# A change to a kernel

A Trainium2 kernel in Tile for eight cores. Each change is traced through the code before it is run; then its result is given, and at the end why.

## The inputs

From the reference program:

~~~python
D_MODEL = 1024
BATCH = 1
SEQ = 2048
DEPTH = 1
N_MEM = 256
RMS_EPS = 1e-6
RG_HEADS = 8
RG_HEAD_DIM = 64
RG_W = RG_HEADS * RG_HEAD_DIM
CONV_WIDTH = 4
LRU_C = 8.0
DA_HEADS = 4
DA_HEAD_DIM = 64
DA_V_DIM = 2 * DA_HEAD_DIM
DA_W = DA_HEADS * DA_V_DIM
LAYER_INDEX = 1
LAMBDA_INIT = 0.8 - 0.6 * math.exp(-0.3 * (LAYER_INDEX - 1))
Q_BLOCK = 128
XA_HEADS = 4
XA_HEAD_DIM = 128
XA_W = XA_HEADS * XA_HEAD_DIM
D_MIX = RG_W + DA_W + XA_W
IN_SPLITS = [RG_W, RG_W,
             DA_HEADS * 2 * DA_HEAD_DIM, DA_HEADS * 2 * DA_HEAD_DIM,
             DA_W, DA_W,
             XA_W, XA_W]
D_IN = sum(IN_SPLITS)
kernel_name = "hymba_style_rglru_diffattn_memxattn_layer"
_first_inputs = setup_float32
_narrow_inputs = setup_float32
~~~

The reference program's inputs, by name, type and shape, before any split over the cores:

~~~text
x: bfloat16 [1, 2048, 1024]
mem: bfloat16 [1, 256, 1024]
g_pre: bfloat16 [1024]
g_mem: bfloat16 [1024]
w_in: bfloat16 [1024, 4096]
w_mem_kv: bfloat16 [1024, 1024]
conv_w: bfloat16 [4, 512]
conv_b: bfloat16 [512]
w_rg_a: bfloat16 [8, 64, 64]
b_rg_a: bfloat16 [512]
w_rg_x: bfloat16 [8, 64, 64]
b_rg_x: bfloat16 [512]
lru_lambda: bfloat16 [512]
lambda_q1: bfloat16 [64]
lambda_k1: bfloat16 [64]
lambda_q2: bfloat16 [64]
lambda_k2: bfloat16 [64]
g_subln: bfloat16 [128]
w_out: bfloat16 [1536, 1024]
g_post: bfloat16 [1024]
~~~

## The kernel

This version passes the check below.

~~~python
import math
import ml_dtypes
import numpy as np
from concourse import bass, mybir
from concourse.replica_groups import get_cc_xor_peer_info
F32 = mybir.dt.float32
BF = mybir.dt.bfloat16
I32 = mybir.dt.int32
AF = mybir.ActivationFunctionType
OP = mybir.AluOpType
AX = mybir.AxisListType
ET = mybir.EngineType
POOL = ET.Pool
LAMBDA_INIT = 0.8 - 0.6 * math.exp(-0.3 * 0)
EPS = 1e-6
RGX, RGG, DQ, DK, DV, DG, XQ, XG = range(8)
SAFE_PROD = (8.0 * 60.0) ** 2
NEG = -1e30
def input_shard_spec():
    return {}
def kernel(tc, ins, outs):
    from contextlib import ExitStack
    nc = tc.nc
    out = outs[0]
    x, mem = ins["x"], ins["mem"]
    sp, act, dve, pe, pool = nc.sync, nc.scalar, nc.vector, nc.tensor, nc.gpsimd
    pid = nc.partition_id()
    h = pid // 2
    j = pid % 2
    ident_np = np.eye(128, dtype=np.float32)
    tri_np = np.triu(np.ones((128, 128), dtype=np.float32))
    neg_np = (1.0 - np.tril(np.ones((128, 128), dtype=np.float32))) * NEG
    cbf = nc.inline_tensor(np.concatenate([ident_np, tri_np, neg_np], axis=1).astype(ml_dtypes.bfloat16), name="cbf_tab")
    jt = np.zeros((8, 128, 4), dtype=np.float32)
    for r in range(8):
        jt[r, :, 0] = r % 2
        jt[r, :, 1] = 1 - r % 2
        jt[r, :, 2] = (1 - r % 2) * NEG
    jtab = nc.inline_tensor(jt, name="j_tab")
    with ExitStack() as es:
        big = es.enter_context(tc.sbuf_pool(name="big", bufs=1))
        wk = es.enter_context(tc.sbuf_pool(name="wk", bufs=2))
        def T(shape, dt, name):
            return big.tile(shape, dt, name=name)
        k_par = [T([128, 1024], BF, f"k_par{m}") for m in range(2)]
        v_par = T([128, 8, 130], BF, "v_par")
        tail_par = T([128, 8, 4], BF, "tail_par")
        carr = T([128, 2, 20], F32, "carr")
        yRA = T([128, 2, 4, 2, 128], BF, "yRA")
        yRD = [T([128, 4, 128], BF, f"yRD{c}") for c in range(2)]
        G = [T([128, 8, 1024], BF, f"G{c}") for c in range(2)]
        consts = T([128, 384], BF, "consts")
        ident, tri, negm = consts[:, 0:128], consts[:, 128:256], consts[:, 256:384]
        jv = T([128, 4], F32, "jv")
        w = T([128, 8, 8, 128], BF, "w")
        wkv = T([128, 8, 2, 128], BF, "wkv")
        wo = T([128, 12, 1024], BF, "wo")
        prow_g = T([16, 128], BF, "prow_g")
        prow = T([16, 128], BF, "prow")
        lamr = T([128, 4, 64], BF, "lamr")
        wga = T([128, 128], BF, "wga")
        wgx = T([128, 128], BF, "wgx")
        gpost = T([128, 1024], BF, "gpost")
        xres = T([128, 2, 1024], BF, "xres")
        early_cm = tc.sbuf_pool(name="early", bufs=1)
        early = early_cm.__enter__()
        xn = early.tile([128, 8, 1024], BF, name="xn")
        memn = T([128, 2, 1024], BF, "memn")
        xv = x[0].rearrange("(i j p) d -> p j i d", j=2, p=128)
        wv = ins["w_in"].rearrange("(k p) (g h f) -> p k h g f", p=128, g=8, h=4)
        def load_x(q):
            sp.dma_start(out=xn[:, 2 * q : 2 * q + 2, :], in_=xv[:, bass.ds(j, 1), 2 * q : 2 * q + 2, :].rearrange("p a i d -> p (a i) d"))
        def load_w(g):
            sp.dma_start(out=w[:, :, g, :], in_=wv[:, :, bass.ds(h, 1), g, :].rearrange("p k a f -> p k (a f)"))
        act.dma_start(out=consts[:], in_=cbf[:, :])
        act.dma_start(out=prow_g[0:8, :], in_=ins["g_pre"].rearrange("(k p) -> k p", p=128))
        act.dma_start(out=prow_g[8:16, :], in_=ins["g_mem"].rearrange("(k p) -> k p", p=128))
        wkvv = ins["w_mem_kv"].rearrange("(k p) (g h f) -> p k h g f", p=128, g=2, h=4)
        load_x(0)
        load_x(1)
        load_x(2)
        load_w(RGX)
        load_x(3)
        for g in (DK, DV, DQ):
            load_w(g)
        sp.dma_start(out=memn[:], in_=mem[0].rearrange("(b p) d -> p b d", p=128))
        for g in range(2):
            sp.dma_start(out=wkv[:, :, g, :], in_=wkvv[:, :, bass.ds(h, 1), g, :].rearrange("p k a f -> p k (a f)"))
        for g in (XQ, RGG, DG, XG):
            load_w(g)
        wov = ins["w_out"].rearrange("(k p) d -> p k d", p=128)
        xr = x[0].rearrange("(c h j p) d -> p c h j d", c=2, h=4, j=2)
        def load_wo(k):
            pool.memset(wo[0:1, k, 0:1], 0.0)
            sp.dma_start(out=wo[:, k : k + 2, :], in_=wov[:, k : k + 2, :])
        def load_post():
            pool.memset(gpost[0:1, 0:1], 0.0)
            sp.dma_start(out=gpost[:], in_=ins["g_post"].rearrange("(a f) -> a f", a=1).broadcast_to([128, 1024]))
            for c in range(2):
                sp.dma_start(out=xres[:, c, :], in_=xr[:, c, bass.ds(h, 1), bass.ds(j, 1), :].rearrange("p a b d -> p (a b d)"))
        pool.dma_start(out=jv[:], in_=jtab[bass.ds(pid, 1), :, :].rearrange("a p f -> (a p) f"))
        pool.memset(prow[:], 0.0)
        pool.dma_start(out=prow[0:4, :], in_=ins["conv_w"][:, bass.ds(h * 128, 128)])
        for n, nm in enumerate(["conv_b", "b_rg_a", "b_rg_x", "lru_lambda"]):
            pool.dma_start(out=prow[4 + n : 5 + n, :], in_=ins[nm].rearrange("(a f) -> a f", a=1)[:, bass.ds(h * 128, 128)])
        pool.dma_start(out=prow[8:9, :], in_=ins["g_subln"].rearrange("(a f) -> a f", a=1))
        pool.memset(wga[:], 0.0)
        pool.memset(wgx[:], 0.0)
        for t, nm in ((wga, "w_rg_a"), (wgx, "w_rg_x")):
            for e in range(2):
                pool.dma_start(out=t[64 * e : 64 * e + 64, 64 * e : 64 * e + 64], in_=ins[nm][bass.ds(h * 2 + e, 1), :, :].rearrange("a p f -> (a p) f"))
        for n, nm in enumerate(["lambda_q1", "lambda_k1", "lambda_q2", "lambda_k2"]):
            pool.dma_start(out=lamr[:, n, :], in_=ins[nm].rearrange("(a f) -> a f", a=1).broadcast_to([128, 64]))
        eps_c = T([128, 1], F32, "eps_c")
        dve.memset(eps_c[:], EPS)
        c16 = T([128, 1], F32, "c16")
        dve.memset(c16[:], 0.0625)
        ind = T([128, 4], BF, "ind")
        dve.memset(ind[:], 0.0)
        dve.memset(ind[0:64, 0:1], 1.0)
        dve.memset(ind[64:128, 1:2], 1.0)
        dve.memset(ind[:, 2:3], 0.5 ** 0.5)
        ones3 = T([3, 1], BF, "ones3")
        dve.memset(ones3[:], 1.0)
        psS = es.enter_context(tc.psum_pool(name="psS", bufs=4))
        psO = es.enter_context(tc.psum_pool(name="psO", bufs=1))
        def stile(dt=F32, n=512):
            return psS.tile([128, n], dt, name="s_ps", tag="s")
        hnT = T([128, 8, 1024], BF, "hnT")
        memT = T([128, 8, 256], BF, "memT")
        k_own = [T([128, 1024], BF, f"k_own{m}") for m in range(2)]
        v_own = T([128, 8, 130], BF, "v_own")
        tail_own = T([128, 8, 4], BF, "tail_own")
        qz = [T([128, 1024], BF, f"qz{m}") for m in range(2)]
        xqT = T([128, 1024], BF, "xqT")
        kmT = T([128, 256], BF, "kmT")
        vm = T([128, 2, 130], BF, "vm")
        sg = {g: T([128, 1024], BF, f"sg{g}") for g in (RGG, DG, XG)}
        rgx = T([128, 8, 132], BF, "rgx")
        yA = T([128, 2, 4, 2, 128], BF, "yA")
        yD = [T([128, 4, 128], BF, f"yD{c}") for c in range(2)]
        pool.memset(v_own[:, :, 128:130], 1.0)
        pool.memset(vm[:, :, 128:130], 1.0)
        for m in range(2):
            oh = slice(64 - 64 * m, 128 - 64 * m)
            for t in (k_own[m], k_par[m]):
                pool.memset(t[oh, :], 0.0)
                pool.memset(t[64 - 64 * m : 65 - 64 * m, :], 1.0)
        ss = T([128, 16], F32, "ss")
        rst = T([128, 16], F32, "rst")
        pG = T([128, 16], F32, "pG")
        gpre, gmem = pG[:, 0:8], pG[:, 8:16]
        def blk(t, b0, n, f=128):
            return t.rearrange("p (b f) -> p b f", f=f)[:, b0 : b0 + n, :]
        def rsqrt_mean(o, s, n):
            act.activation(o, s, AF.Ln, scale=1.0 / n, bias=eps_c[:])
            act.activation(o, o, AF.Exp, scale=-0.5)
        def norm_stats(src, blks, base, late=False):
            hb = []
            for n, b in enumerate(blks):
                sq = wk.tile([128, 1024], BF, name="sqk", tag="sqk")
                col = ss[:, base + b : base + b + 1]
                if n % 2:
                    dve.scalar_tensor_tensor(sq[:], src[:, b, :], 1.0, src[:, b, :], OP.mult, OP.mult, accum_out=col)
                else:
                    act.activation(sq[:], src[:, b, :], AF.Square, accum_out=col)
                if n % 2:
                    rsqrt_mean(rst[:, base + b - 1 : base + b + 1], ss[:, base + b - 1 : base + b + 1], 1024)
                    for bb in (b - 1, b):
                        t = src[:, bb, :] if late else early.tile([128, 1024], BF, name="hn", tag="hn", bufs=4)
                        dve.tensor_scalar(t if late else t[:], src[:, bb, :], rst[:, base + bb : base + bb + 1], None, OP.mult)
                        hb.append(t)
            return hb
        def norm_tr(hb, dstT, g, col0):
            W = len(hb) * 128
            for dk in range(8):
                ps = stile(BF, 1024)
                for b, t in enumerate(hb):
                    pe.transpose(ps[:, b * 128 : b * 128 + 128], t[:, dk * 128 : dk * 128 + 128], ident)
                o = dstT[:, dk, col0 : col0 + W]
                if dk % 2:
                    act.activation(o, ps[:, 0:W], AF.Copy, scale=g[:, dk : dk + 1])
                else:
                    dve.tensor_scalar(o, ps[:, 0:W], g[:, dk : dk + 1], None, OP.mult)
        def projT(g, hf):
            ps = stile()
            for dk in range(8):
                pe.matmul(ps[:], w[:, dk, g, :], hnT[:, dk, hf * 512 : hf * 512 + 512], start=dk == 0, stop=dk == 7)
            return ps
        def gate_half(g, hf):
            ps = projT(g, hf)
            th = wk.tile([128, 512], BF, name="th", tag="th")
            act.activation(th[:], ps[:], AF.Tanh, scale=0.5)
            dve.scalar_tensor_tensor(sg[g][:, hf * 512 : hf * 512 + 512], th[:], 1.0, ps[:], OP.add, OP.mult)
        def gate(g):
            for hf in range(2):
                gate_half(g, hf)
        def proj_k(hf):
            cs = slice(hf * 512, hf * 512 + 512)
            ps = projT(DK, hf)
            act.copy(k_own[0][0:64, cs], ps[0:64, :])
            dve.tensor_copy(k_own[1][64:128, cs], ps[64:128, :])
        def proj_v(hf):
            ps = stile()
            for b in range(4):
                for dk in range(8):
                    pe.matmul(ps[:, b * 128 : b * 128 + 128], hnT[:, dk, (4 * hf + b) * 128 : (4 * hf + b) * 128 + 128], w[:, dk, DV, :], start=dk == 0, stop=dk == 7)
            dve.tensor_copy(v_own[:, 4 * hf : 4 * hf + 4, 0:128], blk(ps[:], 0, 4))
        def proj_x(hf):
            ps = projT(RGX, hf)
            act.copy(rgx[:, 4 * hf : 4 * hf + 4, 4:132], blk(ps[:], 0, 4))
            act.copy(tail_own[:, 4 * hf : 4 * hf + 4, :], blk(ps[:], 0, 4)[:, :, 124:128])
        es.enter_context(tc.manual_schedule())
        act.preload_act_table_set("natural_log_exp_and_others")
        pps = stile(BF, 1024)
        pe.transpose(pps[:, 0:16], prow_g[:], ident[0:16, 0:16])
        dve.tensor_copy(pG[:], pps[:, 0:16])
        hb = norm_stats(xn, (0, 1, 2, 3), 0)
        norm_tr(hb, hnT, gpre, 0)
        hb = norm_stats(xn, (4, 5, 6, 7), 0)
        proj_x(0)
        proj_k(0)
        norm_tr(hb, hnT, gpre, 512)
        early_cm.__exit__(None, None, None)
        rgp = es.enter_context(tc.sbuf_pool(name="rgp", bufs=1, reuse_waits="tile"))
        def R(shape, dt, name):
            return rgp.tile(shape, dt, name=name)
        proj_x(1)
        with tc.collective(
            replica_groups=[list(range(8))],
            shared_outs=[k_par[0][:], k_par[1][:], v_par[:], tail_par[:], carr[:], yRA[:], yRD[0][:], yRD[1][:], G[0][:], G[1][:]],
            sems=8,
        ) as cc:
            s_t, s_kv, s_c, s_a, s_y0, s_y1, s_g0, s_g1 = cc.sems
            s_y, s_g = (s_y0, s_y1), (s_g0, s_g1)
            def arms():
                for arm in tc.SwitchCoreId([POOL], n=256):
                    def peer(x, arm=arm):
                        p = get_cc_xor_peer_info(arm.logical, x, node_id_4=arm.node_id_4)
                        return p, bin(p.peer_dma_mask).count("1")
                    yield arm, arm.logical % 8, peer
            def send(p, dst, src, sem):
                cc.remote_dma(dst, src, remote_sem=sem, pid=p.peer_pid, routing_id=p.peer_routing_id, dma_engine_mask=p.peer_dma_mask)
            for arm, me, peer in arms():
                p, n = peer(1)
                send(p, tail_par[:], tail_own[:], s_t)
                cc.wait_inc(s_t, n, acquire=[tail_par[:]])
            for m in range(2):
                pool.memset(qz[m][64 - 64 * m : 128 - 64 * m, :], 0.0)
            proj_k(1)
            pT = T([128, 16], F32, "pT")
            pps = stile(BF, 1024)
            pe.transpose(pps[:, 0:16], prow[:], ident[0:16, 0:16])
            dve.tensor_copy(pT[:], pps[:, 0:16])
            cw = pT[:, 0:4]
            cb, ba, bx, lrl, gsub = (pT[:, 4 + n : 5 + n] for n in range(5))
            drv = T([128, 8], F32, "drv")
            ba2, bx2, m4sp, m512sp, gs4, lamn, m8sp = (drv[:, n : n + 1] for n in range(7))
            dve.tensor_scalar(ba2, ba, 0.5, None, OP.mult)
            dve.tensor_scalar(bx2, bx, 0.5, None, OP.mult)
            tps = T([128, 9, 4], BF, "tps")
            dve.memset(tps[:, 0, :], 0.0)
            dve.tensor_copy(tps[:, 1:9, :], tail_par[:])
            hal = T([128, 8, 4], F32, "hal")
            dve.tensor_scalar(hal[:], tps[:, 0:8, :], jv[:, 1:2], None, OP.mult)
            dve.scalar_tensor_tensor(rgx[:, :, 0:4], tps[:, 1:9, :], jv[:, 0:1], hal[:], OP.mult, OP.add)
            xc = R([128, 8, 128], F32, "xc")
            xcb = R([128, 1024], BF, "xcb")
            dve.tensor_scalar(xc[:], rgx[:, :, 4:132], cw[:, 3:4], cb, OP.mult, OP.add)
            for k in (2, 1, 0):
                o = xc[:] if k else blk(xcb[:], 0, 8)
                dve.scalar_tensor_tensor(o, rgx[:, :, 1 + k : 129 + k], cw[:, k : k + 1], xc[:], OP.mult, OP.add)
            proj_v(0)
            proj_v(1)
            for arm, me, peer in arms():
                p, n = peer(1)
                for m in range(2):
                    hr = slice(64 * m, 64 * m + 64)
                    send(p, k_par[m][hr, :], k_own[m][hr, :], s_kv)
                send(p, v_par[:], v_own[:], s_kv)
            bq = T([128, 8], F32, "bq")
            nk = T([128, 8], F32, "nk")
            def norms2(pair, col):
                sk = wk.tile([128, 1024], BF, name="sqk", tag="sqk")
                for m in range(2):
                    hr = slice(64 * m, 64 * m + 64)
                    pool.tensor_mul(sk[hr, :], pair[m][hr, :], pair[m][hr, :])
                def mm():
                    ps = stile()
                    for b in range(8):
                        pe.matmul(ps[:, 2 * b : 2 * b + 2], sk[:, b * 128 : b * 128 + 128], ind[:, 0:2], start=True, stop=True)
                    dve.tensor_reduce(col, ps[:, 0:16].rearrange("p (b m) -> p m b", m=2), AX.X, OP.max)
                return mm
            def norms1(src, n, col):
                sk = wk.tile([128, 1024], BF, name="sqk", tag="sqk")
                pool.tensor_mul(sk[:, 0 : 128 * n], src, src)
                def mm():
                    ps = stile()
                    for b in range(n):
                        pe.matmul(ps[:, b : b + 1], sk[:, b * 128 : b * 128 + 128], ind[:, 2:3], start=True, stop=True)
                    dve.tensor_reduce(col, ps[:, 0:n], AX.X, OP.max)
                return mm
            cown = T([128, 20], F32, "cown")
            dve.memset(cown[:, 18:20], 0.0)
            mm_k = norms2(k_own, cown[:, 16:18])
            load_wo(0)
            hb = norm_stats(memn, (0, 1), 8, True)
            sp1 = T([128, 4], F32, "sp1")
            dve.tensor_scalar(sp1[:, 2:3], lrl, -1.0, 0.0, OP.mult, OP.max)
            dve.scalar_tensor_tensor(sp1[:, 0:1], sp1[:, 2:3], 2.0, lrl, OP.mult, OP.add)
            act.activation(sp1[:, 1:2], sp1[:, 0:1], AF.Exp, scale=-1.0)
            act.activation(sp1[:, 1:2], sp1[:, 1:2], AF.Ln, bias=1.0)
            dve.tensor_add(sp1[:, 3:4], sp1[:, 1:2], sp1[:, 2:3])
            dve.tensor_scalar(m4sp, sp1[:, 3:4], -4.0, None, OP.mult)
            dve.tensor_scalar(m8sp, sp1[:, 3:4], -8.0, None, OP.mult)
            dve.tensor_scalar(m512sp, sp1[:, 3:4], -512.0, None, OP.mult)
            dve.tensor_scalar(gs4, gsub, 0.5 * (1.0 - LAMBDA_INIT), None, OP.mult)
            lp = T([128, 2, 64], F32, "lp")
            ls = T([128, 2], F32, "ls")
            for n in range(2):
                dve.tensor_mul(lp[:, n, :], lamr[:, 2 * n, :], lamr[:, 2 * n + 1, :])
            dve.tensor_reduce(ls[:], lp[:], AX.X, OP.add)
            act.activation(ls[:], ls[:], AF.Exp)
            dve.tensor_sub(lamn, ls[:, 1:2], ls[:, 0:1])
            dve.tensor_scalar(lamn, lamn, -LAMBDA_INIT, None, OP.add)
            for hf in range(2):
                ps = projT(DQ, hf)
                act.copy(qz[0][0:64, hf * 512 : hf * 512 + 512], ps[0:64, :])
                dve.tensor_copy(qz[1][64:128, hf * 512 : hf * 512 + 512], ps[64:128, :])
            mm_q = norms2(qz, bq[:, 0:2])
            load_wo(2)
            def rg_gate(wg, b2, th):
                for hf in range(2):
                    ps = stile()
                    pe.matmul(ps[:], wg[:], xcb[:, hf * 512 : hf * 512 + 512], start=True, stop=True)
                    act.activation(th[:, hf * 512 : hf * 512 + 512], ps[:], AF.Tanh, scale=0.5, bias=b2)
            thr = R([128, 1024], F32, "thr")
            thi = R([128, 1024], BF, "thi")
            a = R([128, 8, 128], F32, "a")
            a2 = R([128, 1024], F32, "a2")
            u = R([128, 8, 128], F32, "u")
            hs = R([128, 1024], F32, "hs")
            af, uf = a[:].rearrange("p b f -> p (b f)"), u[:].rearrange("p b f -> p (b f)")
            rg_gate(wga, ba2, thr)
            rg_gate(wgx, bx2, thi)
            act.activation(a2[:], thr[:], AF.Exp, scale=m8sp, bias=m8sp)
            act.preload_act_table_set("natural_log_exp_and_others")
            dve.tensor_scalar(a2[:], a2[:], 1.0 - 2.0 ** -24, None, OP.min)
            act.activation(a2[:], a2[:], AF.Ln, scale=-0.0625, bias=c16[:])
            act.activation(a2[:], a2[:], AF.Exp, scale=0.5)
            act.activation(af, thr[:], AF.Exp, scale=m4sp, bias=m4sp)
            dve.tensor_reduce(cown[:, 0:8], blk(thr[:], 0, 8), AX.X, OP.add)
            act.activation(cown[:, 0:8], cown[:, 0:8], AF.Exp, scale=m4sp, bias=m512sp)
            mm_k()
            norm_tr(hb, memT, gmem, 0)
            dve.scalar_tensor_tensor(uf, thi[:], 1.0, xcb[:], OP.add, OP.mult)
            dve.tensor_mul(uf, uf, a2[:])
            a0 = T([128, 8, 1], F32, "a0")
            dve.tensor_copy(a0[:], a[:, :, 0:1])
            dve.memset(a[:, :, 0:1], 0.0)
            dve.tensor_tensor_scan(hs[:], af, uf, 0.0, OP.mult, OP.add)
            dve.tensor_copy(cown[:, 8:16], blk(hs[:], 0, 8)[:, :, 127])
            for hf in range(2):
                ps = projT(XQ, hf)
                act.copy(xqT[:, hf * 512 : hf * 512 + 512], ps[:])
            ps = stile()
            for dk in range(8):
                pe.matmul(ps[:, 0:256], wkv[:, dk, 0, :], memT[:, dk, :], start=dk == 0, stop=dk == 7)
            act.copy(kmT[:], ps[:, 0:256])
            ps = stile()
            for b in range(2):
                for dk in range(8):
                    pe.matmul(ps[:, b * 128 : b * 128 + 128], memT[:, dk, b * 128 : b * 128 + 128], wkv[:, dk, 1, :], start=dk == 0, stop=dk == 7)
            dve.tensor_copy(vm[:, :, 0:128], blk(ps[:], 0, 2))
            mm_q()
            for arm, me, peer in arms():
                tot = 0
                for xx in (0, 1):
                    p, n = peer(xx)
                    send(p, carr[:, me % 2, :], cown[:], s_c)
                    tot += n
                cc.wait_inc(s_kv, 3 * peer(1)[1], acquire=[k_par[0][:], k_par[1][:], v_par[:]])
                cc.wait_inc(s_c, tot, acquire=[carr[:]])
            mm_m = norms1(kmT[:], 2, nk[:, 2:3])
            mm_x = norms1(xqT[:], 8, bq[:, 2:3])
            for k in (8, 10, 4, 6):
                load_wo(k)
            load_post()
            def flag_check():
                dve.tensor_max(nk[:, 0:2], carr[:, 0, 16:18], carr[:, 1, 16:18])
                kqb = T([128, 2, 32], BF, "kqb")
                dve.memset(kqb[:], 0.0)
                dve.tensor_copy(kqb[:, 0, 0:3], nk[:, 0:3])
                dve.tensor_copy(kqb[:, 1, 0:3], bq[:, 0:3])
                tp = stile(BF, 1024)
                for n in range(2):
                    pe.transpose(tp[0:32, n * 128 : n * 128 + 128], kqb[:, n, :], ident)
                kx = T([3, 4], F32, "kx")
                dve.tensor_reduce(kx[:, 0:2], tp[0:3, 0:256].rearrange("p (n f) -> p n f", f=128), AX.X, OP.max)
                dve.tensor_mul(kx[:, 2:3], kx[:, 0:1], kx[:, 1:2])
                kok = T([3, 1], BF, "kok")
                dve.tensor_scalar(kok[:], kx[:, 2:3], SAFE_PROD, None, OP.is_lt)
                ps = stile()
                pe.matmul(ps[0:1, 0:1], ones3[:], kok[:], start=True, stop=True)
                flag = T([1, 1], I32, "flag")
                dve.tensor_copy(flag[:], ps[0:1, 0:1])
                return flag
            def rg_finish():
                cseq = T([128, 2, 8, 2], F32, "cseq")
                for k in range(2):
                    dve.tensor_copy(cseq[:, k, :, :], carr[:, :, 8 * k : 8 * k + 8].rearrange("p j b -> p b j"))
                cst = T([128, 18], F32, "cst")
                dve.memset(cst[:, 0:1], 0.0)
                dve.tensor_tensor_scan(cst[:, 1:17], cseq[:, 0, :, :].rearrange("p b j -> p (b j)"), cseq[:, 1, :, :].rearrange("p b j -> p (b j)"), 0.0, OP.mult, OP.add)
                cin = T([128, 8, 1], F32, "cin")
                cs2 = cst[:].rearrange("p (b j) -> p b j", j=2)
                dve.tensor_scalar(cin[:], cs2[:, 0:8, 0:1], jv[:, 1:2], None, OP.mult)
                dve.scalar_tensor_tensor(cin[:], cs2[:, 0:8, 1:2], jv[:, 0:1], cin[:], OP.mult, OP.add)
                dve.tensor_mul(cin[:], cin[:], a0[:])
                dve.tensor_add(u[:, :, 0:1], u[:, :, 0:1], cin[:])
                dve.tensor_tensor_scan(hs[:], af, uf, 0.0, OP.mult, OP.add)
                for c in range(2):
                    dve.tensor_mul(yA[:, c, :, 0, :], blk(hs[:], 4 * c, 4), blk(sg[RGG][:], 4 * c, 4))
            XS = 128.0 ** -0.5
            def xattn_parts(c, safe=False):
                P = [wk.tile([128, 512], BF, name="P1", tag="P1", bufs=5) for m in range(2)]
                ox = wk.tile([128, 4, 128], BF, name="ox", tag="ox")
                def probs():
                    for m in range(2):
                        ps = stile()
                        pe.matmul(ps[:], kmT[:, m * 128 : m * 128 + 128], xqT[:, c * 512 : c * 512 + 512], start=True, stop=True)
                        act.activation(P[m][:], ps[:], AF.Exp, scale=XS)
                def probs_safe():
                    for q in range(4):
                        ps = stile()
                        pe.matmul(ps[:, 0:256], xqT[:, c * 512 + q * 128 : c * 512 + q * 128 + 128], kmT[:], start=True, stop=True)
                        mx = wk.tile([128, 1], F32, name="mx", tag="mx")
                        dve.tensor_reduce(mx[:], ps[:, 0:256], AX.X, OP.max)
                        dve.tensor_scalar(mx[:], mx[:], -XS, None, OP.mult)
                        pq = wk.tile([128, 256], BF, name="pq", tag="pq")
                        act.activation(pq[:], ps[:, 0:256], AF.Exp, scale=XS, bias=mx[:])
                        pt = stile(BF, 1024)
                        for m in range(2):
                            pe.transpose(pt[:, m * 128 : m * 128 + 128], pq[:, m * 128 : m * 128 + 128], ident)
                        for m in range(2):
                            dve.tensor_copy(P[m][:, q * 128 : q * 128 + 128], pt[:, m * 128 : m * 128 + 128])
                def weighted():
                    for qq in range(2):
                        o = stile()
                        for q in range(2):
                            for m in range(2):
                                pe.matmul(o[:, q * 129 : q * 129 + 129], P[m][:, (2 * qq + q) * 128 : (2 * qq + q) * 128 + 128], vm[:, m, 0:129], start=m == 0, stop=m == 1)
                        rx = wk.tile([128, 2], F32, name="rx", tag="rx")
                        dve.reciprocal(rx[:], o[:, 0:258].rearrange("p (q f) -> p q f", f=129)[:, :, 128])
                        for q in range(2):
                            dve.tensor_scalar(ox[:, 2 * qq + q, :], o[:, q * 129 : q * 129 + 128], rx[:, q : q + 1], None, OP.mult)
                def gated():
                    tp = stile(BF, 1024)
                    for q in range(4):
                        pe.transpose(tp[:, q * 128 : q * 128 + 128], ox[:, q, :], ident)
                    dve.scalar_tensor_tensor(yA[:, c, :, 1, :], blk(tp[:], 0, 4), 0.5, blk(sg[XG][:], 4 * c, 4), OP.mult, OP.mult)
                return (probs_safe if safe else probs), weighted, gated
            gate(RGG)
            mm_m()
            mm_x()
            fin0 = xattn_parts(0)
            fin0[0]()
            gate_half(XG, 0)
            fin0[1]()
            gate_half(XG, 1)
            fin0[2]()
            fin1 = xattn_parts(1)
            fin1[0]()
            rg_finish()
            gate_half(DG, 0)
            fin1[1]()
            flag = flag_check()
            gate_half(DG, 1)
            fin1[2]()
            act.preload_act_table_set("natural_log_exp_and_others")
            fv = nc.values_load(flag[:], engines=[ET.PE, ET.Activation, ET.DVE, ET.SP], min_val=0, max_val=3)
            with tc.If(fv < 3):
                for c in range(2):
                    for f in xattn_parts(c, True):
                        f()
                mcol = T([128, 32], BF, "mcol")
                dve.memset(mcol[:], 0.0)
                for m in range(2):
                    for b in range(8):
                        mx4 = wk.tile([128, 8], F32, name="mx4", tag="mx4")
                        dve.memset(mx4[:], NEG)
                        for s, kk in ((0, k_own[m]), (1, k_par[m])):
                            for g0 in range(0, b + 1, 4):
                                nb = min(4, b + 1 - g0)
                                ps = stile()
                                pe.matmul(ps[:, 0 : nb * 128], qz[m][:, b * 128 : b * 128 + 128], kk[:, g0 * 128 : (g0 + nb) * 128], start=True, stop=True)
                                full = nb if g0 + nb <= b else nb - 1
                                slot = 4 * s + 2 * (g0 // 4)
                                if full:
                                    dve.tensor_reduce(mx4[:, slot : slot + 1], ps[:, 0 : full * 128], AX.X, OP.max)
                                if full < nb:
                                    dg = wk.tile([128, 128], F32, name="dg", tag="dg")
                                    pd = ps[:, full * 128 : full * 128 + 128]
                                    if s == 0:
                                        dve.tensor_add(dg[:], pd, negm)
                                    else:
                                        dve.tensor_scalar(dg[:], pd, jv[:, 2:3], None, OP.add)
                                    dve.tensor_reduce(mx4[:, slot + 1 : slot + 2], dg[:], AX.X, OP.max)
                        mm = wk.tile([128, 1], F32, name="mm", tag="mm")
                        dve.tensor_reduce(mm[:], mx4[:], AX.X, OP.max)
                        dve.tensor_scalar(mcol[:, 8 * m + b : 8 * m + b + 1], mm[:], -1.0, None, OP.mult)
                tp = stile(BF, 1024)
                pe.transpose(tp[0:32, 0:128], mcol[:], ident)
                mrow = T([32, 128], BF, "mrow")
                dve.tensor_copy(mrow[:], tp[0:32, 0:128])
                for m in range(2):
                    for b in range(8):
                        sp.dma_start(out=qz[m][64 - 64 * m : 65 - 64 * m, b * 128 : b * 128 + 128], in_=mrow[8 * m + b : 8 * m + b + 1, :])
            def finalize(c, q, O):
                r = wk.tile([128, 2], F32, name="r", tag="r")
                t = wk.tile([128, 128], F32, name="t", tag="t")
                o = wk.tile([128, 128], F32, name="o", tag="o")
                osq = wk.tile([128, 128], F32, name="osq", tag="osq")
                s1 = wk.tile([128, 2], F32, name="s1", tag="s1")
                ob = wk.tile([128, 128], BF, name="ob", tag="ob")
                def combine():
                    dve.reciprocal(r[:], O[:, 0:258].rearrange("p (q f) -> p q f", f=129)[:, :, 128])
                    dve.tensor_scalar(r[:, 1:2], r[:, 1:2], lamn, None, OP.mult)
                    dve.tensor_scalar(t[:], O[:, 0:128], r[:, 0:1], None, OP.mult)
                    dve.scalar_tensor_tensor(o[:], O[:, 129:257], r[:, 1:2], t[:], OP.mult, OP.add)
                    dve.scalar_tensor_tensor(osq[:], o[:], 1.0, o[:], OP.mult, OP.mult, accum_out=s1[:, 0:1])
                def norm():
                    rsqrt_mean(s1[:, 1:2], s1[:, 0:1], 128)
                    dve.tensor_scalar(ob[:], o[:], s1[:, 1:2], None, OP.mult)
                def gated():
                    tp = stile(BF, 1024)
                    pe.transpose(tp[:, 0:128], ob[:], ident)
                    dve.scalar_tensor_tensor(yD[c][:, q, :], tp[:, 0:128], gs4, sg[DG][:, (4 * c + q) * 128 : (4 * c + q) * 128 + 128], OP.mult, OP.mult)
                return combine, norm, gated
            def scores(c, O, i, s, m):
                off = max(i - 4 * c, 0) * 128
                kk = k_own if s == 0 else k_par
                P = wk.tile([128, 512], BF, name="P1", tag="P1", bufs=5)
                S = stile()
                pe.matmul(S[:, off:512], kk[m][:, i * 128 : i * 128 + 128], qz[m][:, c * 512 + off : c * 512 + 512], start=True, stop=True)
                act.activation(P[:, off:], S[:, off:], AF.Exp, scale=0.125)
                if i >= 4 * c:
                    d = P[:, off : off + 128]
                    if s == 0:
                        dve.tensor_mul(d, d, tri)
                    else:
                        dve.tensor_scalar(d, d, jv[:, 0:1], None, OP.mult)
                return P
            def values(c, O, i, s, m, P):
                v = v_own if s == 0 else v_par
                for q in reversed(range(max(i - 4 * c, 0), 4)):
                    pe.matmul(O[q][:, m * 129 : m * 129 + 129], P[:, q * 128 : q * 128 + 128], v[:, i, 0:129], start=i == 0 and s == 0 and m == 0, stop=i == 4 * c + q and s == 1, skip_group_check=True)
            def dattn(c, after, extra=()):
                O = [psO.tile([128, 512], F32, name=f"o{q}", tag=f"o{q}") for q in range(4)]
                units = [(c, O, i, s, m) for i in range(4 * c + 4) for s in (0, 1) for m in (0, 1)]
                events = [(at, f) for at, f in extra]
                Ps = {}
                AHEAD = 3
                for n in range(len(units) + AHEAD):
                    if n < len(units):
                        Ps[n] = scores(*units[n])
                    for f in [f for at, f in events if at == n]:
                        f()
                    p = n - AHEAD
                    if p >= 0:
                        values(*units[p], Ps.pop(p))
                        _, _, i, s, m = units[p]
                        if s == 1 and m == 1 and i >= 4 * c:
                            q = i - 4 * c
                            cmb, nrm, gtd = finalize(c, q, O[q])
                            cmb()
                            events += [(n + 3, nrm), (n + 6, gtd)]
                            if q == 3:
                                events.append((n + 6, lambda: after(c)))
                return [f for at, f in sorted(((a, n_) for n_, (a, _) in enumerate(events)), key=lambda z: z) for f in [events[f][1]] if at >= len(units) + AHEAD]
            def exchange_A():
                for arm, me, peer in arms():
                    for c in (0, 1):
                        for hx in range(4):
                            p, n = peer(2 * hx)
                            send(p, yRA[:, c, me // 2, :, :], yA[:, c, (me // 2) ^ hx, :, :], s_a)
            def exchange(c):
                for arm, me, peer in arms():
                    tot = sum(peer(2 * hx)[1] for hx in range(4))
                    for hx in range(4):
                        p, n = peer(2 * hx)
                        send(p, yRD[c][:, me // 2, :], yD[c][:, (me // 2) ^ hx, :], s_y[c])
                    if c == 0:
                        cc.wait_inc(s_a, 2 * tot, acquire=[yRA[:]])
                    cc.wait_inc(s_y[c], tot, acquire=[yRD[c][:]])
            def outproj_A(c, hf, ps, types=(0, 1)):
                for t in types:
                    for hh in range(4):
                        pe.matmul(ps[:], yRA[:, c, hh, t, :], wo[:, 8 * t + hh, hf * 512 : hf * 512 + 512], start=t + hh == 0, stop=False)
            def outproj_D(c, hf, ps):
                for hh in range(4):
                    pe.matmul(ps[:], yRD[c][:, hh, :], wo[:, 4 + hh, hf * 512 : hf * 512 + 512], start=False, stop=hh == 3)
            ov = out[0].rearrange("(c r p) d -> p c r d", c=2, r=8)
            class Finish:
                def __init__(self, c):
                    self.c = c
                    self.sy = wk.tile([128, 4], F32, name="sy", tag="sy")
                    self.t1 = wk.tile([128, 1024], BF, name="t1", tag="t1", bufs=1)
                    self.ot = wk.tile([128, 1024], BF, name="ot", tag="ot", bufs=1)
                    self.y = [None, None]
                def square(self, hf, ps):
                    sq = wk.tile([128, 512], BF, name="sq", tag="sq")
                    act.activation(sq[:], ps[:], AF.Square, accum_out=self.sy[:, hf : hf + 1])
                    self.y[hf] = ps
                def spill(self, hf):
                    y = wk.tile([128, 512], F32, name="ysp", tag="ysp")
                    dve.tensor_copy(y[:], self.y[hf][:])
                    self.y[hf] = y
                def scale(self):
                    dve.tensor_add(self.sy[:, 2:3], self.sy[:, 0:1], self.sy[:, 1:2])
                    rsqrt_mean(self.sy[:, 3:4], self.sy[:, 2:3], 1024)
                def emit(self, hf):
                    c, t1, ot = self.c, self.t1, self.ot
                    cs = slice(hf * 512, hf * 512 + 512)
                    dve.scalar_tensor_tensor(t1[:, cs], self.y[hf][:], self.sy[:, 3:4], gpost[:, cs], OP.mult, OP.mult)
                    dve.tensor_add(ot[:, cs], t1[:, cs], xres[:, c, cs])
                def gather(self):
                    c = self.c
                    for arm, me, peer in arms():
                        p, n = peer(me)
                        send(p, G[c][:, me, :], self.ot[:], s_g[c])
                        if me == 0:
                            cc.wait_inc(s_g[c], sum(peer(xx)[1] for xx in range(8)), acquire=[G[c][:]])
                    sp.dma_start(out=ov[:, c, :, :], in_=G[c][:], cond=pid == 0)
            exchange_A()
            rest = dattn(0, exchange)
            f0 = Finish(0)
            cur = {}
            def burst(hf, part):
                if part == 0:
                    cur[hf] = stile()
                ps = cur[hf]
                if part < 2:
                    outproj_A(0, hf, ps, (part,))
                else:
                    outproj_D(0, hf, ps)
            extra = [(2 + 3 * n, f) for n, f in enumerate(rest)]
            B = 13
            for hf in range(2):
                for part in range(3):
                    extra.append((B + 5 * hf + part, lambda hf=hf, part=part: burst(hf, part)))
                extra.append((B + 5 * hf + 3, lambda hf=hf: f0.square(hf, cur[hf])))
                extra.append((B + 5 * hf + 3, lambda hf=hf: f0.spill(hf)))
            extra += [(B + 11, f0.scale), (B + 12, lambda: f0.emit(0)), (B + 13, lambda: f0.emit(1)), (B + 13, f0.gather)]
            rest = dattn(1, exchange, extra)
            pp = [stile() for hf in range(2)]
            rest.pop(0)()
            outproj_A(1, 0, pp[0])
            for f in rest:
                f()
            outproj_A(1, 1, pp[1])
            f1 = Finish(1)
            for hf in range(2):
                outproj_D(1, hf, pp[hf])
                f1.square(hf, pp[hf])
            f1.scale()
            f1.emit(0)
            f1.emit(1)
            f1.gather()
~~~

## The check

Each version is built for the chip and then run in the instruction-level simulator with its race detector on. The run must end, and the outputs must be finite and agree with the reference within bounds. A version can fail by a data race, a semaphore race, a deadlock, NaN or inf, wrong values, a read of memory that it has not written, or a refusal by the build. The simulator fills memory that was never written with NaN and refuses most reads of bytes that still belong to an earlier tile. Tile gives a tile its slot at its first write; tiles of one tag take their slots in the order in which the code first writes them, while other ready work may be reordered; a deadlock over slots is found when the kernel is built.

## Change 1, to the kernel above

~~~diff
--- before.py
+++ after.py
@@ -304,7 +304,24 @@
             dve.memset(cown[:, 18:20], 0.0)
             mm_k = norms2(k_own, cown[:, 16:18])
             load_wo(0)
-            hb = norm_stats(memn, (0, 1), 8, True)
+            for hf in range(2):
+                ps = projT(DQ, hf)
+                act.copy(qz[0][0:64, hf * 512 : hf * 512 + 512], ps[0:64, :])
+                dve.tensor_copy(qz[1][64:128, hf * 512 : hf * 512 + 512], ps[64:128, :])
+            mm_q = norms2(qz, bq[:, 0:2])
+            load_wo(2)
+            def rg_gate(wg, b2, th):
+                for hf in range(2):
+                    ps = stile()
+                    pe.matmul(ps[:], wg[:], xcb[:, hf * 512 : hf * 512 + 512], start=True, stop=True)
+                    act.activation(th[:, hf * 512 : hf * 512 + 512], ps[:], AF.Tanh, scale=0.5, bias=b2)
+            thr = R([128, 1024], F32, "thr")
+            thi = R([128, 1024], BF, "thi")
+            a = R([128, 8, 128], F32, "a")
+            a2 = R([128, 1024], F32, "a2")
+            u = R([128, 8, 128], F32, "u")
+            hs = R([128, 1024], F32, "hs")
+            af, uf = a[:].rearrange("p b f -> p (b f)"), u[:].rearrange("p b f -> p (b f)")
             sp1 = T([128, 4], F32, "sp1")
             dve.tensor_scalar(sp1[:, 2:3], lrl, -1.0, 0.0, OP.mult, OP.max)
             dve.scalar_tensor_tensor(sp1[:, 0:1], sp1[:, 2:3], 2.0, lrl, OP.mult, OP.add)
@@ -323,24 +340,6 @@
             act.activation(ls[:], ls[:], AF.Exp)
             dve.tensor_sub(lamn, ls[:, 1:2], ls[:, 0:1])
             dve.tensor_scalar(lamn, lamn, -LAMBDA_INIT, None, OP.add)
-            for hf in range(2):
-                ps = projT(DQ, hf)
-                act.copy(qz[0][0:64, hf * 512 : hf * 512 + 512], ps[0:64, :])
-                dve.tensor_copy(qz[1][64:128, hf * 512 : hf * 512 + 512], ps[64:128, :])
-            mm_q = norms2(qz, bq[:, 0:2])
-            load_wo(2)
-            def rg_gate(wg, b2, th):
-                for hf in range(2):
-                    ps = stile()
-                    pe.matmul(ps[:], wg[:], xcb[:, hf * 512 : hf * 512 + 512], start=True, stop=True)
-                    act.activation(th[:, hf * 512 : hf * 512 + 512], ps[:], AF.Tanh, scale=0.5, bias=b2)
-            thr = R([128, 1024], F32, "thr")
-            thi = R([128, 1024], BF, "thi")
-            a = R([128, 8, 128], F32, "a")
-            a2 = R([128, 1024], F32, "a2")
-            u = R([128, 8, 128], F32, "u")
-            hs = R([128, 1024], F32, "hs")
-            af, uf = a[:].rearrange("p b f -> p (b f)"), u[:].rearrange("p b f -> p (b f)")
             rg_gate(wga, ba2, thr)
             rg_gate(wgx, bx2, thi)
             act.activation(a2[:], thr[:], AF.Exp, scale=m8sp, bias=m8sp)
@@ -351,6 +350,10 @@
             act.activation(af, thr[:], AF.Exp, scale=m4sp, bias=m4sp)
             dve.tensor_reduce(cown[:, 0:8], blk(thr[:], 0, 8), AX.X, OP.add)
             act.activation(cown[:, 0:8], cown[:, 0:8], AF.Exp, scale=m4sp, bias=m512sp)
+            hb = norm_stats(memn, (0, 1), 8, True)
+            for hf in range(2):
+                ps = projT(XQ, hf)
+                act.copy(xqT[:, hf * 512 : hf * 512 + 512], ps[:])
             mm_k()
             norm_tr(hb, memT, gmem, 0)
             dve.scalar_tensor_tensor(uf, thi[:], 1.0, xcb[:], OP.add, OP.mult)
@@ -360,9 +363,6 @@
             dve.memset(a[:, :, 0:1], 0.0)
             dve.tensor_tensor_scan(hs[:], af, uf, 0.0, OP.mult, OP.add)
             dve.tensor_copy(cown[:, 8:16], blk(hs[:], 0, 8)[:, :, 127])
-            for hf in range(2):
-                ps = projT(XQ, hf)
-                act.copy(xqT[:, hf * 512 : hf * 512 + 512], ps[:])
             ps = stile()
             for dk in range(8):
                 pe.matmul(ps[:, 0:256], wkv[:, dk, 0, :], memT[:, dk, :], start=dk == 0, stop=dk == 7)
@@ -471,13 +471,10 @@
             fin0[2]()
             fin1 = xattn_parts(1)
             fin1[0]()
+            flag = flag_check()
+            fin1[1]()
             rg_finish()
-            gate_half(DG, 0)
-            fin1[1]()
-            flag = flag_check()
-            gate_half(DG, 1)
             fin1[2]()
-            act.preload_act_table_set("natural_log_exp_and_others")
             fv = nc.values_load(flag[:], engines=[ET.PE, ET.Activation, ET.DVE, ET.SP], min_val=0, max_val=3)
             with tc.If(fv < 3):
                 for c in range(2):
@@ -537,47 +534,59 @@
                     pe.transpose(tp[:, 0:128], ob[:], ident)
                     dve.scalar_tensor_tensor(yD[c][:, q, :], tp[:, 0:128], gs4, sg[DG][:, (4 * c + q) * 128 : (4 * c + q) * 128 + 128], OP.mult, OP.mult)
                 return combine, norm, gated
-            def scores(c, O, i, s, m):
+            def scores(c, O, i, s, ms):
                 off = max(i - 4 * c, 0) * 128
+                W, nm = 512 - off, len(ms)
                 kk = k_own if s == 0 else k_par
                 P = wk.tile([128, 512], BF, name="P1", tag="P1", bufs=5)
                 S = stile()
-                pe.matmul(S[:, off:512], kk[m][:, i * 128 : i * 128 + 128], qz[m][:, c * 512 + off : c * 512 + 512], start=True, stop=True)
-                act.activation(P[:, off:], S[:, off:], AF.Exp, scale=0.125)
+                for n, m in enumerate(ms):
+                    pe.matmul(S[:, n * W : n * W + W], kk[m][:, i * 128 : i * 128 + 128], qz[m][:, c * 512 + off : c * 512 + 512], start=True, stop=True)
+                act.activation(P[:, 0 : nm * W], S[:, 0 : nm * W], AF.Exp, scale=0.125)
                 if i >= 4 * c:
-                    d = P[:, off : off + 128]
+                    d = P[:, 0 : nm * W].rearrange("p (m w) -> p m w", m=nm)[:, :, 0:128]
                     if s == 0:
-                        dve.tensor_mul(d, d, tri)
+                        dve.tensor_mul(d, d, tri.unsqueeze(1).broadcast_to([128, nm, 128]))
                     else:
                         dve.tensor_scalar(d, d, jv[:, 0:1], None, OP.mult)
                 return P
-            def values(c, O, i, s, m, P):
+            def values(c, O, i, s, ms, P):
                 v = v_own if s == 0 else v_par
-                for q in reversed(range(max(i - 4 * c, 0), 4)):
-                    pe.matmul(O[q][:, m * 129 : m * 129 + 129], P[:, q * 128 : q * 128 + 128], v[:, i, 0:129], start=i == 0 and s == 0 and m == 0, stop=i == 4 * c + q and s == 1, skip_group_check=True)
-            def dattn(c, after, extra=()):
+                q0 = max(i - 4 * c, 0)
+                W = 512 - 128 * q0
+                for q in reversed(range(q0, 4)):
+                    for n, m in enumerate(ms):
+                        lo = n * W + (q - q0) * 128
+                        pe.matmul(O[q][:, m * 129 : m * 129 + 129], P[:, lo : lo + 128], v[:, i, 0:129], start=i == 0 and s == 0 and m == 0, stop=i == 4 * c + q and s == 1, skip_group_check=True)
+            def dattn(c, after, extra=(), lag=(3, 6)):
                 O = [psO.tile([128, 512], F32, name=f"o{q}", tag=f"o{q}") for q in range(4)]
-                units = [(c, O, i, s, m) for i in range(4 * c + 4) for s in (0, 1) for m in (0, 1)]
-                events = [(at, f) for at, f in extra]
+                units = []
+                for i in range(4 * c + 4):
+                    for s in (0, 1):
+                        for ms in ((0, 1),) if i >= 4 * c + 2 else ((0,), (1,)):
+                            units.append((c, O, i, s, ms))
+                events = [(at, n, f) for n, (at, f) in enumerate(extra)]
                 Ps = {}
                 AHEAD = 3
-                for n in range(len(units) + AHEAD):
+                total = len(units) + AHEAD
+                for n in range(total):
                     if n < len(units):
                         Ps[n] = scores(*units[n])
-                    for f in [f for at, f in events if at == n]:
+                    for _, _, f in sorted((e for e in events if e[0] == n), key=lambda e: e[1]):
                         f()
                     p = n - AHEAD
                     if p >= 0:
                         values(*units[p], Ps.pop(p))
-                        _, _, i, s, m = units[p]
-                        if s == 1 and m == 1 and i >= 4 * c:
+                        _, _, i, s, ms = units[p]
+                        if s == 1 and ms[-1] == 1 and i >= 4 * c:
                             q = i - 4 * c
                             cmb, nrm, gtd = finalize(c, q, O[q])
                             cmb()
-                            events += [(n + 3, nrm), (n + 6, gtd)]
+                            a, b = min(n + lag[0], total), min(n + lag[1], total + 1)
+                            events += [(a, len(events), nrm), (b, len(events) + 1, gtd)]
                             if q == 3:
-                                events.append((n + 6, lambda: after(c)))
-                return [f for at, f in sorted(((a, n_) for n_, (a, _) in enumerate(events)), key=lambda z: z) for f in [events[f][1]] if at >= len(units) + AHEAD]
+                                events.append((b, len(events), lambda: after(c)))
+                return [f for at, _, f in sorted((e for e in events if e[0] >= total), key=lambda e: (e[0], e[1]))]
             def exchange_A():
                 for arm, me, peer in arms():
                     for c in (0, 1):
@@ -631,9 +640,10 @@
                         send(p, G[c][:, me, :], self.ot[:], s_g[c])
                         if me == 0:
                             cc.wait_inc(s_g[c], sum(peer(xx)[1] for xx in range(8)), acquire=[G[c][:]])
-                    sp.dma_start(out=ov[:, c, :, :], in_=G[c][:], cond=pid == 0)
+                    for r in range(0, 8, 2):
+                        sp.dma_start(out=ov[:, c, r : r + 2, :], in_=G[c][:, r : r + 2, :], cond=pid == 0)
             exchange_A()
-            rest = dattn(0, exchange)
+            rest = dattn(0, exchange, [(2, lambda: gate_half(DG, 0)), (5, lambda: gate_half(DG, 1)), (6, lambda: act.preload_act_table_set("natural_log_exp_and_others"))], (4, 7))
             f0 = Finish(0)
             cur = {}
             def burst(hf, part):
@@ -644,8 +654,8 @@
                     outproj_A(0, hf, ps, (part,))
                 else:
                     outproj_D(0, hf, ps)
-            extra = [(2 + 3 * n, f) for n, f in enumerate(rest)]
-            B = 13
+            extra = [(1 + n, f) for n, f in enumerate(rest)]
+            B = 11
             for hf in range(2):
                 for part in range(3):
                     extra.append((B + 5 * hf + part, lambda hf=hf, part=part: burst(hf, part)))
~~~

### Trace

1. The hunks, in order.
- Hunks 1 and 2: the DQ projection, `mm_q = norms2(qz, ...)`, `load_wo(2)`, `rg_gate` and the `R` tiles move above the `sp1` block. `norm_stats(memn...)` leaves its place. Tags `sqk` (2 slots) and `s` (4 PSUM slots).
- Hunks 3 and 4: `norm_stats(memn)` and the XQ projection land before `mm_k()`. Tags `sqk`, `s`; tiles `memn`, `ss`, `rst`, `xqT`.
- Hunk 5: `flag_check` and `fin1[1]` precede `rg_finish`; both DG gates and a table preload leave.
- Hunk 6: `scores` and `values` take a tuple `ms` and pack S and P; `dattn` gets mixed units, `lag` and clamped events. Tags `s`, `P1`, `ob`, `o`, `s1`; banks `o0..o3`.
- Hunk 7: the output DMA is split in four; DG gates and the preload become events of `dattn(0)`.
- Hunk 8: the rest events go to `1 + n`, and `B = 11`.

2. Hunks 1 to 4, `sqk`. First writes are now k's `sk`, q's `sk`, mem0 (ACT Square), mem1 (DVE). Before, they were k, mem0, mem1, q. Both slots are held by `sk` tiles when mem0 wants one. Does mem0 wait on something behind it? k's `sk` is released by the matmuls of `mm_k()`, on PE, later in the text. PE's `s` order is DQ0, DQ1, wga0, wga1, wgx0, wgx1, XQ0, XQ1, mm_k. XQ0, XQ1 and mm_k take slots after wga0, wga1 and wgx0, which earlier ACT Tanh instructions free. No XQ copy, which sits behind mem0 on ACT, is needed. So PE reaches mm_k's matmuls and k's slot comes free.

3. Does mem1 then get a slot? q's `sk` is released only by `mm_q()`, whose `ps` follows the eight `norm_tr` tiles in tag `s`. Those tiles need `hb`, made after mem1's sum. If mem1 had to take q's slot in rotation, that would be a cycle: mem1, `norm_tr`, `mm_q`, mem1. But mem0's tile has only one accessor, the Square, so it is released at once, and a slot taken from a free pool can be that one. The kernel hands out slots at the first write, which suits a free pool. The old order gives some support: there, rotation would put mem1 on k's slot, waiting for mm_k, whose PSUM turn needs DQ0 freed by a `dve.tensor_copy` written after mem1. That stops an in-order DVE, yet that version passes. The point closes under free-slot allocation and stays the largest risk.

4. Data in hunks 1 to 4. `qz` has its zero and one rows from pool memsets earlier, and hnT is complete after the second `norm_tr`. `lamn`, `m4sp`, `m8sp` and `m512sp` are still computed before the Exp lines that read them. `thr` and the others are only named earlier; their first writes stay in `rg_gate` and after. `xqT` is written before `mm_x = norms1(xqT...)`. `mm_q()` still precedes `flag_check`. Closed.

5. Hunk 5. `flag_check` reads `carr` (acquired), `nk[:, 2:3]` from `mm_m()` and `bq[:, 0:3]` from `mm_q()` and `mm_x()`; all were called before. `rg_finish` needs `sg[RGG]`, written by `gate(RGG)`, and writes `yA`, which `exchange_A` sends later. The `If` body reads no `sg[DG]`. The removed preload: the Trainium skill's ScalarE page says a compiler pass puts a load before every activation that needs one, so Exp is not evaluated with a missing table.

6. Hunk 6, packing. For c=0: i=0 has W=512, one m, S columns 0:512. i=1 has W=384. i=2 has off=256, W=256, two m, 512 columns. i=3 has W=128, 256 columns. All fit one bank. The second `start=True` in that bank clears bits, not data, by the Trainium skill's PSUM page, and the first product is complete, so it stays. The mask view `(p m w)` cut to `0:128` is the diagonal block of each m, and `tri` is repeated over m. Both DVE inputs are SBUF operands starting at partition 0.

7. `values`: `lo = n * W + (q - q0) * 128`. For i=2, q=3, m=1: 256+128=384, the last 128 columns. For i=3: 0 and 128. `start` occurs once per O bank at i=0, s=0, m=0; m=1 then finds clear bits and overwrites its disjoint columns 129:258. Paired units begin at i=2 for c=0 and i=6 for c=1, so i=0 is never paired. After q's finalize, later units start at q0=q+1. No read of a bank still being accumulated.

8. Events, c=0: 12 units, total=15. Finalize falls at n=6, 10, 12, 14; nrm at 10, 14, 15, 15; gtd at 13, 16, 16, 16. DG gates run at 2 and 5, before the first gtd at 13. `o` and `s1` have two slots: q2's combine at 12 follows q0's nrm at 10; q3's at 14 follows q1's nrm, since events run before values. `P1` needs four live of five.

9. `ob` has two slots. The rest is nrm q2, nrm q3, gtd q1, gtd q2, gtd q3, after. nrm q3 needs q1's slot, freed by the transpose of gtd q1, written later. Can that transpose run? In `dattn(1)` it follows score matmuls 0 to 3, whose PSUM slots are freed by ACT exps and which have no DVE mask (i=0 is below 4). Its `tp` takes a slot ACT frees. So DVE waits on PE, PE not on that DVE write. No cycle.

10. c=1: 28 units, total=31. Finalize at 22, 26, 28, 30; nrm 25, 29, 31, 31; gtd 28, 32, 32, 32. The same rest order follows `pp`; `outproj_A(1, 0, pp[0])` holds one slot and gtd q1's `tp` another, leaving room. PE again does not wait on nrm q3.

11. Hunk 8: `after` is sixth, at n=6, so `exchange(0)` with its waits is written before burst at 11. Bursts 11 to 13 and 16 to 18, scale 22, emits 23 and 24, gather 24: all below 31. One `cur` bank is held at a time.

12. Hunk 7: `r` = 0, 2, 4, 6 covers all eight rows of G, disjoint DRAM rows, each under `cond=pid == 0`, after the acquire of `G[c]`. No semaphore count changes: sends and `wait_inc` totals are untouched.

13. Weighing. Indices, accumulation flags and semaphore totals hold. The riskiest new access is mem1's `sqk` write, closed by mem0's tile having no reader after `act.activation(sq[:], ..., accum_out=col)`; strict rotation or strictly textual allocation would give a deadlock at the build. The `ob` reuse is the weaker form of the same risk. The forecast leans to a pass, with deadlock as the alternative.

Verdict before the run: it passes the check (chance of passing: 64 in 100).

### Result

The version passed the check.

## Why change 1 passed

A near version read memory that it had not written, or went out of bounds:

~~~text
concourse.bass_interp.WorkerFailure: Worker process crashed during simulation: 4 (exit code 1)
Worker 4 raised RuntimeError: Attempt to read data for sbuf tensor yD0_203 (id: 50) accessed memory that's uninitialized
~~~

From that version to this one:

~~~diff
--- before.py
+++ after.py
@@ -583,7 +583,5 @@
                             cmb, nrm, gtd = finalize(c, q, O[q])
                             cmb()
-                            a, b = n + lag[0], n + lag[1]
-                            if n == total - 1:
-                                a, b = total, total + 1
+                            a, b = min(n + lag[0], total), min(n + lag[1], total + 1)
                             events += [(a, len(events), nrm), (b, len(events) + 1, gtd)]
                             if q == 3:
~~~

The place that could most easily have broken is the order of `after(c)` behind all four `gtd` writes. `exchange(0)` sends `yD[c][:, (me // 2) ^ hx, :]` for hx 0 to 3, so it reads every q of `yD0`.

For c=0 there are 12 units and `total` is 15. Finalize falls at n = 6, 10, 12, 14, with `lag` (4, 7). `min(n + lag[1], total + 1)` puts the `gtd` events at 13, 16, 16, 16 and `after` at 16. The tie is settled by the counter `len(events)`, which is largest for `after`. The returned list is therefore nrm q2, nrm q3, gtd q1, gtd q2, gtd q3, after.

The near version clamped only the finalize at `n == total - 1`. Its gtd events fell at 13, 17, 19, 16 and `after` at 16, so the sends came before gtd q1 and gtd q2. The message names `yD0` as read uninitialized; in the printed code the only reads of `yD0` are these sends. Its c=1 would also have misordered, gtd q2 at 34 against `after` at 32 (not run).

The deciding rule comes from the code's sort and the message. In the earlier passing kernel, every finalize used the same unclamped `n + 6`, which kept `after` last.

On a chip. No chip run of this version is shown, and a pass in the simulator leaves that open.

The trace in hindsight. The forecast was right. Steps 8 and 9 decide it: gtd "13, 16, 16, 16" and the order ending "gtd q3, after" recount correctly. They do not ask what a send before a `gtd` would read, so the real risk closes only by the listed order.

Step 4 is false in "`qz` has its zero and one rows": the memset on `qz` writes only 0.0; the 1.0 rows are in `k_own` and `k_par`. The same step counts `lamn` among the values that Exp lines read; its reader, once it is computed, is the `dve.tensor_scalar` in `combine`. Nothing turned on either.

Step 3 rested on a guess about slot choice. The pass settles that its feared build deadlock does not occur here, and likewise for the `ob` reuse in steps 9 and 10.

To carry over. When a change makes the spacing of deferred events uneven, list the clamped times and tie-break order of the last few, and check that the send comes after every write of the buffer it reads.
